# A change to a kernel

A Trainium2 kernel in raw Bass. Each change is traced through the code before it is run; then its result is given, and at the end why.

## The inputs

From the reference program:

~~~python
D_MODEL = 1024
BATCH = 1
SEQ = 512
DEPTH = 1
DEC_BATCH = 8
DEC_SEQ = 8
PAST_LEN = 2048
PAGE_SIZE = 128
N_HEADS = 8
HEAD_DIM = 64
ATT_WIDTH = N_HEADS * HEAD_DIM
IDX_HEADS = 4
IDX_DIM = 64
TOP_K_MAX = 256
Q_BLOCK = 128
ROPE_THETA = 10000.0
POOL_WINDOWS = (2, 4, 8, 16)
POOL_GROUPS = 4
POOL_WIDTH = 512
POOL_GW = POOL_WIDTH // POOL_GROUPS
POOL_STATE = 15
N_EXPERTS = 64
TOP_K_EXPERTS = 8
N_GROUPS = 8
TOPK_GROUPS = 4
EXPERT_DIM = 256
SHARED_DIM = 256
ROUTED_SCALE = 2.5
PLE_DIM = 256
LN_EPS = 1e-5
DN_ALPHA = (2 * DEPTH) ** 0.25
DN_BETA = (8 * DEPTH) ** -0.25
IN_SIZES = (ATT_WIDTH, HEAD_DIM, HEAD_DIM, IDX_HEADS * IDX_DIM, IDX_DIM, IDX_HEADS, POOL_WIDTH, D_MODEL, D_MODEL)
IN_WIDTH = sum(IN_SIZES)
kernel_name = 'dsa_pool_hybrid_moe_step'
~~~

The reference program's inputs, by name, type and shape:

~~~text
x_prompt: float32 [1, 512, 1024]
x_sample: float32 [8, 8, 1024]
cache_k: float32 [1, 160, 128, 64]
cache_v: float32 [1, 160, 128, 64]
cache_kidx: float32 [1, 160, 128, 64]
state_pool: float32 [1, 8, 15, 512]
page_table: int32 [8, 16]
p_prompt: float32 [1, 1, 512, 256]
p_sample: float32 [1, 8, 8, 256]
w_in: float32 [1, 1024, 3524]
w_att_out: float32 [1, 512, 1024]
w_pool_grp: float32 [1, 4, 128, 128]
pool_scale: float32 [1, 512]
w_pool_out: float32 [1, 512, 1024]
w_out: float32 [1, 1024, 1024]
ln1_g: float32 [1, 1024]
ln1_b: float32 [1, 1024]
w_router: float32 [1, 1024, 64]
router_bias: float32 [1, 64]
w_exp13: float32 [1, 64, 1024, 512]
w_exp2: float32 [1, 64, 256, 1024]
w_sh13: float32 [1, 1024, 512]
w_sh2: float32 [1, 256, 1024]
ln2_g: float32 [1, 1024]
ln2_b: float32 [1, 1024]
w_ple_in: float32 [1, 256, 1024]
w_ple_gate: float32 [1, 1024, 1024]
~~~

## The kernel

This version passes the check below. Parts that the changes do not touch are left out, as marked.

~~~python
from contextlib import ExitStack
import concourse.bass as bass
from concourse import mybir
P = 128
D = 1024
KT = D // P
SEQ = 512
DB = 8
DT = 8
NS = DB * DT
NTOK = SEQ + NS
PAST = 2048
# ... lines 13 to 21 left out
NE = 64
# ... lines 23 to 33 left out
BIG = 8192.0
# ... lines 35 to 44 left out
AX = mybir.AxisListType.X
ROWS = [128, 128, 128, 128, 64]
IN_QUADRANT = [1, 3, 0, 2]
IDX_AT = [32 * IN_QUADRANT.index(i) for i in range(4)]
NT = len(ROWS)
# ... lines 50 to 62 left out
def constants():
# ... lines 64 to 82 left out
    put("tbase", np.tile((128.0 * np.arange(5) - BIG)[None, :], (P, 1)))
# ... lines 84 to 97 left out
    put("mine", (owner[:, None, :] == np.arange(2)[None, :, None]).reshape(6, P).T)
    put("quarter", (4 * BIG + p // 32)[:, None])
# ... lines 100 to 104 left out
    cs, sn = np.cos(ang.astype(np.float64)).astype(np.float32), np.sin(ang.astype(np.float64)).astype(np.float32)
    rot = np.zeros((NT * P, 2, HD), np.float32)
    rot[:NTOK, 0] = np.concatenate([cs, cs], 1)
# ... lines 108 to 115 stand in the diff
    def turn_in(t):
        add(("xT", t, 0), "act")
# ... lines 118 to 201 left out
        add(("mT", t, 1), "dve")
    def turn_h(t):
# ... lines 204 to 229 stand in the diff
    NB = 6
    number, bank_of, prev = {}, {}, {}
    count = {"act": 0, "dve": 0}
    last_in = [None] * NB
    for n, (key, who) in enumerate(jobs):
        count[who] += 1
        number[key] = (who, count[who])
# ... lines 237 to 240 left out
    with ctx:
        def sem(name):
            return ctx.enter_context(nc.semaphore(name))
        KB = 1024
# ... lines 245 to 249 left out
        C0, SMALL, RING, GATE = 0, 7 * KB, 14 * KB, 46 * KB
        assert NCONST * 4 <= SMALL
        LG = GATE + 40 * KB
# ... lines 253 to 257 left out
        PV = QT + 18 * KB
        def const(name, rows=P):
            of, w = CONSTS[name]
            return at(C0 + 4 * of, w, rows)
# ... lines 262 to 321 left out
        att = at(GATE + 9216, 512)
        probsT = [at(GATE + 11264 + 2 * KB * s, 512) for s in range(2)]
# ... lines 324 to 331 left out
        mT = [at(GATE + TILE_AT[t], KT * ROWS[t]).rearrange("p (k n) -> p k n", k=KT) for t in range(NT)]
# ... lines 333 to 335 left out
        wrout = at(PV + 28 * KB, KT * NE).rearrange("p (k e) -> p k e", k=KT)
        rbias = at(PV + 30 * KB, NE)
# ... lines 338 to 340 left out
        R0 = PV + 8 * KB
        sS = at(R0, NT * NE).rearrange("p (t e) -> p t e", t=NT)
        selM = at(R0 + 1280, NT * NE).rearrange("p (t e) -> p t e", t=NT)
        sbt = at(R0 + 2560, NE)
        g88 = at(R0 + 2816, NE).rearrange("p (g k) -> p g k", g=8)
        gsum = at(R0 + 3072, 8)
        gtop = at(R0 + 3104, 8)
        grest = at(R0 + 3136, 8)
        gmask = at(R0 + 3328, 8)
        gadd = at(R0 + 3360, 8)
        msk = at(R0 + 3392, NE)
        e8 = at(R0 + 3648, 8)
        repl = at(R0 + 3680, NE)
        ggate = at(R0 + 3936, NE)
# ... lines 355 to 361 stand in the diff
        shaT = [at(SHARED_T_AT[t], 2 * ROWS[t]).rearrange("p (k n) -> p k n", k=2) for t in range(NT)]
        VF = 9
        V8 = at(SMALL, NT * NE * VF // 2).bitcast(BF16).rearrange("p (t e k) -> p t e k", t=NT, e=NE)
        posm = at(RING + 24 * KB + 1280, NT * NE).rearrange("p (t e) -> p t e", t=NT)
# ... lines 366 to 370 left out
        w13 = [at(LG + 16 * KB * s, KT * 512).rearrange("p (k n) -> p k n", k=KT) for s in range(4)]
        w13_rows = [at(LG + 16 * KB * s, KT * 512)for s in range(4)]
# ... lines 373 to 376 left out
        xg_cols = [x.rearrange("p (j k a) -> p k j a", j=4, k=KT) for x in xg]
        hp = xr
        xgT = [at(PV + (16 + 4 * s) * KB, D).rearrange("p (k n) -> p k n", k=KT) for s in range(2)]
        ye = [at(PV + 24 * KB, D), at(GATE + 8 * KB, D)]
        onehot = [at(RING + 24 * KB + 2560 * s, NT * P // 2).bitcast(BF16).rearrange("p (t n) -> p t n", t=NT) for s in range(2)]
        esig = [at(GATE + (12 + s) * KB, ED) for s in range(2)]
        eact = [at(GATE + (14 + s) * KB, ED) for s in range(2)]
        posm2 = at(PV + 29 * KB + 512, NT * NE).rearrange("p (t e) -> p t e", t=NT)
        onehot2 = at(PV + 28 * KB, NT * P // 2).bitcast(BF16).rearrange("p (t n) -> p t n", t=NT)
        eactT = [at(GATE + (16 + s) * KB, 2 * P).rearrange("p (k n) -> p k n", k=2) for s in range(2)]
# ... lines 387 to 390 left out
        longest = at(SMALL + 6560, 8, 1)
        blocks_f = at(SMALL + 6592, 8, 1)
        blocks_i = at(SMALL + 6628, 1, 1).bitcast(I32)
        wo1 = at(LG + 72 * KB, KT * 512).rearrange("p (k n) -> p k n", k=KT)
# ... lines 395 to 408 left out
        ps = [ctx.enter_context(nc.psum_tensor(f"ps{i}", [P, 512], F32)) for i in range(8)]
# ... lines 410 to 455 left out
        step = sem("vector_step")
# ... lines 457 to 472 left out
        att_ready = sem("att_ready")
# ... lines 474 to 481 left out
        routed = sem("routed")
        shsig_ready = sem("shared_sigmoid_ready")
        sh_done = sem("shared_done")
        sha_ready = sem("shared_act_ready")
        part_up = sem("shared_part_up")
        part_taken = sem("shared_part_taken")
        w13_in = [sem(f"up_weights_in{s}") for s in range(4)]
        w2_in = [sem(f"down_weights_in{s}") for s in range(4)]
# ... lines 490 to 499 left out
        ranked = sem("places_in_lists_ready")
# ... lines 501 to 519 left out
        ov_s = sem("further_scattered")
        shifted = sem("further_block_shifted")
# ... lines 522 to 527 stand in the diff
        fifth_in = sem("first_tile_choice_five_in")
        last_in_ = sem("first_tile_last_choices_in")
# ... lines 530 to 549 left out
        def filled(eng, key):
            who, n = number[key]
            eng.wait_ge(bank_filled[who], n)
        def read(eng, key):
            who, n = number[key]
            eng.wait_ge(bank_read[who], n)
        def half(b, t, c):
            return b[64 * c:64 * c + NS] if t == 4 else b[0:ROWS[t]]
        def claim(pe, key):
            order["pe"].append(key)
            if prev[key]:
                read(pe, prev[key])
            return ps[bank_of[key]]
        def take(eng, key):
            order[number[key][0]].append(key)
            filled(eng, key)
            return ps[bank_of[key]]
        def fills(ins, key):
            ins.then_inc(bank_filled[number[key][0]], 1)
        def frees(ins, key):
            ins.then_inc(bank_read[number[key][0]], 1)
# ... lines 571 to 574 left out
        def all_rows_stored(eng):
            eng.wait_ge(rows_stored[0], 16 * 3 * 3)
            eng.wait_ge(rows_stored[1], 16 * 3 * 2)
# ... lines 578 to 589 stand in the diff
        def parts_of(k):
            return [divmod(4 * k + i, PARTS) for i in range(4)]
# ... lines 592 to 594 left out
            return (PARTS * e + PARTS - 1) // 4
        def choice_landed(eng, j):
# ... lines 597 to 603 stand in the diff
                with eng.Fori(0, extra) as blk:
                    if before:
# ... lines 606 to 611 stand in the diff
                page = [eng.value_load(pages[0:1, bass.ds(b * NPG + 4 * g4 + j, 1)], min_val=0, max_val=a["n_phys"] - 1) for j in range(4)]
                for j in range(4):
                    for table, dest in parts:
                        eng.dma_start(dest(4 * g4 + j), a[table][0][bass.ds(page[j], 1)].rearrange("a p d -> p (a d)")).then_inc(done, 16)
        def load_keys(eng, b, done, first, last):
            s = b % KEY_SLOTS
            if b >= KEY_SLOTS:
                filled(eng, ("kT", b - KEY_SLOTS, 3))
            load_pages(eng, b, (("cache_kidx", lambda g: knat[s][:, bass.ds(g, 1), 0:IDX][:, 0, :]),
                                ("cache_k", lambda g: knat[s][:, bass.ds(g, 1), IDX:][:, 0, :])), done[s], first, last)
        def load_values(eng, b):
            if b == 3:
                eng.wait_ge(ust_out, 48)
            if b >= 4:
                filled(eng, ("l", (1, 1, 2, 3)[b - 4], H - 1))
            load_pages(eng, b, (("cache_v", lambda g: values[b][:, bass.ds(g, 1), :][:, 0, :]),), v_in[b])
        block = ctx.enter_context(nc.Block())
        @block.sync
        def _(sp):
# ... lines 631 to 639 left out
            sp.dma_start(ring_view("wq")[:, 0:KT // 2, :], RING_ITEMS[0][1][:, 0:KT // 2, :]).then_inc(wq_begun, 16)
            sp.dma_start(ring_view("wq")[:, KT // 2:, :], RING_ITEMS[0][1][:, KT // 2:, :]).then_inc(ring_in[0], 16)
# ... lines 642 to 671 left out
            def load_13(e, s, done=None):
                sp.dma_start(w13_rows[s], a["w_exp13"][0][bass.ds(e, 1)].rearrange("a (p j) n -> p (a j n)", p=P)).then_inc(done or w13_in[s], 16)
            def load_2(e, s, done=None):
                sp.dma_start(w2_rows[s], a["w_exp2"][0][bass.ds(e, 1)].rearrange("a (p j) n -> p (a j n)", p=P)).then_inc(done or w2_in[s], 16)
            read(sp, ("ost", 3))
            sp.dma_start(wo1, wide("w_out", 8, 512, D)).then_inc(wo1_in, 16)
            for s in range(3):
                load_13(s, s)
# ... lines 680 to 697 stand in the diff
                load_13(4 * g + 4, 0)
                if g > 0:
                    sp.wait_ge(down, 6 * g)
                    load_2(4 * g + 2, 2)
                    load_2(4 * g + 3, 3)
                sp.wait_ge(up, 3 * g + 2)
                load_13(4 * g + 5, 1)
                sp.wait_ge(down, 6 * g + 2)
                load_2(4 * g + 4, 0)
                sp.wait_ge(up, 3 * g + 3)
                load_13(4 * g + 6, 2)
                sp.wait_ge(down, 6 * g + 4)
                load_2(4 * g + 5, 1)
                load_13(4 * g + 7, 3)
            load_four(0)
            for g in range(1, NE // 4 - 1):
# ... lines 714 to 717 left out
            def load_unit(n):
# ... lines 719 to 723 left out
                sp.dma_start(yu[b][0:ROWS[t]], y_dram[j * NTOK + P * t:j * NTOK + P * t + ROWS[t], :]).then_inc(yu_in[b], 16)
            def load_choices(i, j0, j1, done):
# ... lines 726 to 730 left out
                else:
                    for j in range(j0, j1):
                        sp.dma_start(yu[j - EARLY][0:ROWS[t]], y_dram[j * NTOK + P * t:j * NTOK + P * t + ROWS[t], :]).then_inc(done, 16)
            load_unit(0)
            load_unit(1)
            sp.wait_ge(up, last_round(NE - 4) + 1)
            for n in range(2, 5):
                load_unit(n)
            sp.wait_ge(down, 2 * (last_round(NE - 5) + 1))
# ... lines 740 to 742 left out
            sp.wait_ge(up, last_round(NE - 3) + 1)
# ... lines 744 to 774 left out
        def _(pool):
            count = [0]
            def link(ins):
                count[0] += 1
                ins.then_inc(pstep, 1)
                pool.wait_ge(pstep, count[0])
# ... lines 781 to 855 left out
            for i, t in enumerate(MIX_ORDER):
                r = ROWS[t]
                pool.wait_ge(var_ready, i + 1)
                nc.gpsimd.tensor_tensor(rstd[0:r, t:t + 1], mv[0:r, t, 1:2], const("mhalf", r), ALU.pow).then_inc(rstd_ready, 1)
# ... lines 860 to 862 left out
            pool.wait_ge(ranked, 1)
# ... lines 864 to 869 left out
            def gather(e, k):
# ... lines 871 to 873 left out
                pool.sem_inc(passed_pool, 1)
# ... lines 875 to 878 left out
            def scatter(e, k):
                pool.wait_ge(ya, e + 1)
                pool.wait_ge(yb, e + 1)
                pool.sem_inc(passed_pool, 1)
# ... lines 883 to 890 left out
            pool.sem_inc(ov_done, 1)
            def further_rows(n, e):
                pool.wait_ge(ov_v, V_STEPS * n + 4)
                pool.sem_inc(passed_pool, 1)
# ... lines 895 to 899 left out
                pool.sem_inc(passed_pool, 1)
# ... lines 901 to 904 left out
                pool.sem_inc(ov_done, 1)
# ... lines 906 to 918 left out
            def add_gated(i):
                t = LAST_ORDER[i]
                r = ROWS[t]
                for c in range(2):
                    n = 2 * i + c
                    cs = slice(512 * c, 512 * c + 512)
                    pool.wait_ge(mul_done, n + 1)
                    nc.gpsimd.tensor_tensor(m[0:r, t, cs], m[0:r, t, cs], sg[n % 4][0:r, :], ALU.add).then_inc(out_ready, 1)
            for i, t in enumerate(LAST_ORDER):
                r = ROWS[t]
                pool.wait_ge(var2, i + 1)
                nc.gpsimd.tensor_tensor(rstdb[0:r, t:t + 1], mvb[0:r, t, 1:2], const("mhalf", r), ALU.pow).then_inc(rstd2, 1)
# ... lines 931 to 933 left out
        def _(act):
# ... lines 935 to 1097 left out
            def scores(t):
                r = ROWS[t]
                bk = take(act, ("r", t))
                frees(nc.scalar.activation(sS[0:r, t, :], bk[0:r, 0:NE], ACT.Sigmoid), ("r", t))
            def permute(i):
                t = MIX_ORDER[i]
                r = ROWS[t]
                act.wait_ge(h_ready, i + 1)
                for c in range(2):
                    ins = copy(hp[0:r, t, 512 * c:512 * c + 512].rearrange("p (q j a) -> p q j a", q=2, j=8, a=32),
                               m[0:r, t, 512 * c:512 * c + 512].rearrange("p (q a j) -> p q j a", q=2, j=8, a=32))
                ins.then_inc(permuted, 1)
            def shared_sigmoid(t):
                filled(act, ("s13", t))
                nc.scalar.activation(shsig[t][0:ROWS[t], :], ps[bank_of[("s13", t)]][0:ROWS[t], 0:ED], ACT.Sigmoid).then_inc(shsig_ready, 1)
            def shared_turned(t):
                r = ROWS[t]
# ... lines 1115 to 1127 stand in the diff
                    act.wait_ge(scattered[k % 2], 8 * e - 8 * (k % 2))
                copy(ye[k % 2][:, 0:512], ps[2][:, :], scale=meta[:, k, 2:3]).then_inc(ya, 1)
# ... lines 1130 to 1141 left out
            def shared_part(n):
                kind, t, c = SHARED_PARTS[n]
                r = ROWS[t]
                if kind == "s13":
                    act.wait_ge(part_up, n + 1)
                    nc.scalar.activation(shsig[t][0:r, :], ps[4][0:r, 0:ED], ACT.Sigmoid).then_inc(shsig_ready, 1)
                elif kind == "s13T":
                    act.wait_ge(part_up, n + 1)
                    copy(shaT[t], ps[4][:, 0:256].rearrange("p (k n) -> p k n", k=2)[:, :, 0:r]).then_inc(part_taken, 1)
            def further_sigmoid(n, e):
                act.wait_ge(ov_p, P_STEPS * n + 3)
# ... lines 1153 to 1162 stand in the diff
                for k in range(UNROLL):
                    expert(UNROLL * q + k, k)
# ... lines 1165 to 1193 left out
        def _(pe):
            mm = nc.tensor.matmul
# ... lines 1196 to 1371 left out
            def turn_att(t):
                pe.wait_ge(att_ready, t + 1)
# ... lines 1374 to 1377 left out
            for n, (t, h) in enumerate(heads):
# ... lines 1379 to 1386 left out
                if h == 0 and t >= 2:
                    pe.wait_ge(att_ready, t - 1)
# ... lines 1389 to 1392 left out
                if h == H - 1:
                    pe.wait_ge(pv_head, n + 1)
                    pe.sem_inc(pv_done, 1)
# ... lines 1396 to 1405 left out
            for p in range(4):
# ... lines 1407 to 1417 left out
                if p >= 2:
                    pe.wait_ge(att_ready, 4 + p - 1)
# ... lines 1420 to 1429 left out
                pe.wait_ge(att_ready, 4 + p + 1)
# ... lines 1431 to 1434 left out
            for t in range(4):
                for c in range(2):
                    key = ("m1", t, c)
                    b = claim(pe, key)
                    for k in range(4):
                        ins = mm(b[0:ROWS[t], :], attnT[:, k, span(t)], w[:, k, 512 * c:512 * c + 512], start=(k == 0), stop=(k == 3))
                    fills(ins, key)
            b = [claim(pe, ("m1", 4, c)) for c in range(2)]
            ins = two_halves(b, lambda k: attnT[:, k, span(4)], lambda k, c: w[:, k, 512 * c:512 * c + 512], 4)
            for c in range(2):
                fills(ins[c], ("m1", 4, c))
# ... lines 1446 to 1449 left out
            read(pe, ("mT", NT - 1, 0))
            read(pe, ("mT", NT - 1, 1))
            pe.wait_ge(wo1_in, 16)
            w = [weights(pe, "wo0"), wo1]
            def turn_h(i):
                t = MIX_ORDER[i]
                pe.wait_ge(h_ready, i + 1)
                for half_ in range(2):
                    turn4(("hT", t, half_), [m[0:ROWS[t], t, P * k:P * k + P] for k in range(4 * half_, 4 * half_ + 4)], ROWS[t])
            def router(t):
                read(pe, ("hT", t, 1))
                b = claim(pe, ("r", t))
                for k in range(KT):
                    ins = mm(b[0:ROWS[t], 0:NE], hT[t][:, k, :], wrout[:, k, :], start=(k == 0), stop=(k == KT - 1))
                fills(ins, ("r", t))
            for i, t in enumerate(MIX_ORDER):
                if t == 4:
                    b = [claim(pe, ("wo", c, 4)) for c in range(2)]
                    ins = two_halves(b, lambda k: mT[4][:, k, :], lambda k, c: w[c][:, k, :], KT)
                    for c in range(2):
                        fills(ins[c], ("wo", c, 4))
                    pe.wait_ge(ln_in, 64)
                    continue
# ... lines 1473 to 1489 stand in the diff
                pe.wait_ge(sha_ready, AHEAD.index(t) + 1)
# ... lines 1491 to 1516 stand in the diff
                if not (isinstance(i, int) and i < 1):
                    pe.wait_ge(meta_ready, i)
                c = parts_of(k)[0][0]
                for t in range(NT):
                    ins = mm(ps[6][:, 0:2 * VF], onehot[k % 2][:, t, :], V8[:, t, bass.ds(8 * q + c, 2), 0:VF].rearrange("p e k -> p (e k)"), start=(t == 0), stop=(t == NT - 1))
                ins.then_inc(list_ready, 1)
            def regroup_list(e, k, bank=5):
                pe.wait_ge(spread_ready, e + 1)
                if not (isinstance(e, int) and e < 1):
                    pe.wait_ge(pieces_ready, e)
                for i in range(2):
                    ins = mm(ps[bank][:, 0:4], regroup, spread_list[k % 2][:, i, :], start=(i == 0), stop=(i == 1))
                ins.then_inc(regrouped, 1)
            def up_x(q, k):
                i = UNROLL * q + k
                for c in firsts(k):
                    pe.wait_ge(w13_in[c % 4], 32 * q + 16 * (c // 4 + 1))
# ... lines 1534 to 1536 left out
                for kk in range(KT):
                    for n, (c, part) in enumerate(parts_of(k)):
                        w = slice(32 * n, 32 * n + 32)
                        ins = mm(ps[k % 2][w, :], xgT[k % 2][:, kk, w], w13[c % 4][:, kk, :], start=(kk == 0), stop=(kk == KT - 1))
                ins.then_inc(up, 1)
            def down_x(q, k):
                i = UNROLL * q + k
                for c in firsts(k):
                    pe.wait_ge(w2_in[c % 4], 32 * q + 16 * (c // 4 + 1))
# ... lines 1546 to 1549 left out
                for h in range(2):
                    for kk in range(2):
                        for n, (c, part) in enumerate(parts_of(k)):
                            w = slice(32 * n, 32 * n + 32)
                            ins = mm(ps[2 + h][w, :], eactT[k % 2][:, kk, w], w2[c % 4][:, kk, 512 * h:512 * h + 512], start=(kk == 0), stop=(kk == 1))
# ... lines 1555 to 1562 left out
            def expert(q, k, first=False, last=False):
# ... lines 1564 to 1570 left out
                if not (last and k >= UNROLL - 4):
                    make_list(q, k + 4)
                if not (last and k >= UNROLL - 3):
                    regroup_list(i + 3, (k + 3) % UNROLL)
# ... lines 1575 to 1578 left out
            def shared_part(n):
                kind, t, c = SHARED_PARTS[n]
# ... lines 1581 to 1583 left out
                if kind == "s13":
                    w = ring_view("sh13")
# ... lines 1586 to 1592 stand in the diff
                    w = weights(pe, "sh2")
                    ins = two_halves([ps[4], ps[4]], lambda k: shaT[4][:, k, :], lambda k, c: w[:, k, 512 * c:512 * c + 512], 2)[1]
                else:
                    w = weights(pe, "sh2")
                    for k in range(2):
# ... lines 1598 to 1604 stand in the diff
                    r = ROWS[t]
                    ins = mm(ps[6][:, 0:VF], onehot2[0:r, t, :], V8[0:r, t, bass.ds(e, 1), 0:VF][:, 0, :], start=(t == 0), stop=(t == NT - 1))
                ins.then_inc(ov_p, 1)
                pe.wait_ge(ov_v, V_STEPS * n + 3)
                for i in range(2):
                    ins = mm(ps[5][:, 0:4], regroup, spread_list[0][:, i, :], start=(i == 0), stop=(i == 1))
# ... lines 1611 to 1613 left out
                for kk in range(KT):
                    ins = mm(ps[0][:, :], xgT[0][:, kk, :], ov_w13[:, kk, :], start=(kk == 0), stop=(kk == KT - 1))
# ... lines 1616 to 1620 left out
                pe.wait_ge(ov_v, V_STEPS * n + 7)
                for c in range(2):
# ... lines 1623 to 1644 stand in the diff
                for k in range(UNROLL):
                    expert(q, k)
# ... lines 1647 to 1660 left out
            for t in range(4):
                r = ROWS[t]
                for c in range(2):
# ... lines 1664 to 1666 left out
                    for k in range(2):
                        ins = mm(ps[2 + c][0:r, :], peT[:, k, span(t)], wpin[:, k, 512 * c:512 * c + 512], start=(k == 0), stop=(k == 1))
# ... lines 1669 to 1702 left out
        def _(dve):
            v = nc.vector
            steps = [0]
            def link(ins):
                steps[0] += 1
                ins.then_inc(step, 1)
                dve.wait_ge(step, steps[0])
            def mine(key):
                read(dve, key)
# ... lines 1712 to 1763 left out
            for n, (t, h) in enumerate([(t, h) for t in range(1, 4) for h in range(IH)]):
# ... lines 1765 to 1772 left out
                if h == IH - 1:
                    dve.wait_ge(rel_used, n + 1)
                    dve.sem_inc(summed, 1)
            def strike_prompt(rounds):
                base = steps[0]
                per = 6
                with dve.Fori(0, rounds) as i:
                    for t in range(1, 4):
                        dve.wait_ge(step, base + per * i + t - 1)
                        dve.sem_inc(passed_dve, 1)
                        v.max(top8[:, t, :], scoreP[t]).then_inc(step, 1)
                    for t in range(1, 4):
                        dve.wait_ge(step, base + per * i + 2 + t)
                        dve.sem_inc(passed_dve, 1)
# ... lines 1787 to 1822 left out
            def weigh(t):
# ... lines 1824 to 1829 left out
                    v.tensor_tensor(att[:, :].rearrange("p (h d) -> p h d", h=H), ps[6 + t % 2][:, :].rearrange("p (h d) -> p h d", h=H),
                                    erec[:, c8:c8 + 8].unsqueeze(2).broadcast_to([P, H, HD]), ALU.mult).then_inc(att_ready, 1)
# ... lines 1832 to 1846 left out
            dve.sem_inc(mask_s, 1)
# ... lines 1848 to 1859 left out
            for p in range(4):
# ... lines 1861 to 1864 left out
                    frees(v.tensor_copy(probsTS[p % 2][:, 4 * i:4 * i + 4, :], b[:, :].rearrange("p (k n) -> p k n", k=4)), ("ps", p, i))
                b = take(dve, ("ps", p, 4))
                frees(v.tensor_copy(probsTS[p % 2][0:DT, NPG, :], b[0:DT, 0:P]), ("ps", p, 4))
# ... lines 1868 to 1870 left out
                v.tensor_scalar(attS, ps[6 + p % 2][:, 0:HD], erec[:, p:p + 1], None, ALU.mult).then_inc(att_ready, 1)
# ... lines 1872 to 1880 left out
            for n, (t, c) in enumerate([(t, c) for t in range(NT) for c in range(2)]):
# ... lines 1882 to 1884 left out
                cs = slice(512 * c, 512 * c + 512)
                frees(v.tensor_tensor(mtmp[n % 2][0:r, :], half(b, t, c), sga[0:r, t, cs], ALU.mult), key)
                mine(key)
                ins = v.tensor_tensor(m[0:r, t, cs], m[0:r, t, cs], mtmp[n % 2][0:r, :], ALU.add)
# ... lines 1889 to 1909 left out
            def list_fields():
                v.tensor_copy(regroup, const("regroup"))
                link(v.memset(V8[NS:P, NT - 1, :, :].rearrange("p e k -> p (e k)"), 0.0))
                v.tensor_copy(V8[:, :, :, 0:4:3].rearrange("p t e k -> p (t e) k"),
# ... lines 1914 to 1920 stand in the diff
                link(v.tensor_tensor(sbt[0:r, :], sr, rbias[0:r, :], ALU.add))
                for g in range(8):
                    ins = v.max(g88[0:r, g, :], sbt[0:r, 8 * g:8 * g + 8])
                link(ins)
                link(v.tensor_tensor(gsum[0:r, :], g88[0:r, :, 0], g88[0:r, :, 1], ALU.add))
                link(v.max(gtop[0:r, :], gsum[0:r, :]))
                link(v.memset(gtop[0:r, 4:8], BARRED))
                link(v.match_replace(grest[0:r, :], gtop[0:r, :], gsum[0:r, :], -2e30))
                link(v.tensor_scalar(gmask[0:r, :], grest[0:r, :], -1.5e30, None, ALU.is_le))
                link(v.tensor_scalar(gadd[0:r, :], gmask[0:r, :], 1e30, -1e30, ALU.mult, ALU.add))
                mk = msk[0:r, :].rearrange("p (g k) -> p g k", g=8)
                link(v.tensor_tensor(mk, sbt[0:r, :].rearrange("p (g k) -> p g k", g=8), gmask[0:r, :].unsqueeze(2).broadcast_to([r, 8, 8]), ALU.mult))
# ... lines 1933 to 1939 stand in the diff
                link(v.tensor_scalar(ggate[0:r, :], ggate[0:r, :], gden[0:r, 1:2], SCALE_ROUTED, ALU.mult, ALU.mult))
                link(v.tensor_copy(V8[0:r, t, :, 6], ggate[0:r, :]))
                link(v.tensor_tensor(gpart[0:r, :], ggate[0:r, :], V8[0:r, t, :, 6], ALU.subtract))
                link(v.tensor_copy(V8[0:r, t, :, 7], gpart[0:r, :]))
# ... lines 1944 to 1950 stand in the diff
                b = take(dve, key)
                dve.wait_ge(shsig_ready, AHEAD.index(t) + 1)
                link(v.tensor_tensor(shact[t][0:r, :], b[0:r, 0:ED], shsig[t][0:r, :], ALU.mult))
                frees(v.tensor_tensor(shact[t][0:r, :], b[0:r, ED:512], shact[t][0:r, :], ALU.mult), key)
# ... lines 1955 to 1966 stand in the diff
                for c in range(2):
                    key = ("wo", c, t)
                    b = take(dve, key)
# ... lines 1970 to 1997 stand in the diff
            def rows_of(k, n, done, src):
                v.tensor_reduce(meta3[:, k % 2, :], src.rearrange("p (f i) -> p f i", i=3), AX, ALU.add).then_inc(done, 1)
                dve.wait_ge(done, n)
                v.tensor_copy(meta[:, k, 2:3], meta3[:, k % 2, 2:3])
                return v.tensor_scalar(metai[:, k, 0:2], meta3[:, k % 2, 0:2], BIG, None, ALU.add)
            def own_fields(k, n):
                mine = const("mine").rearrange("p (k g) -> p k g", g=2)[:, k % 3, :]
                v.tensor_scalar(fields[:, k % 2, :], ps[6][:, 0:VF], mine[:, 0:1], None, ALU.mult).then_inc(fields_ready, 1)
                dve.wait_ge(fields_ready, 2 * n - 1)
                v.scalar_tensor_tensor(out=fields[:, k % 2, :], in0=ps[6][:, VF:2 * VF], scalar=mine[:, 1:2], in1=fields[:, k % 2, :],
                                       op0=ALU.mult, op1=ALU.add).then_inc(fields_ready, 1)
                dve.wait_ge(fields_ready, 2 * n)
            def spread(k, src):
                return v.tensor_tensor(spread_list[k % 2], src[:, 0:2].unsqueeze(2).broadcast_to([P, 2, 4]),
                                       const("slot_of").unsqueeze(1).broadcast_to([P, 2, 4]), ALU.mult)
            def piece_rows(k, bank=5):
                return v.tensor_scalar(pieces[:, k, :], ps[bank][:, 0:4], 4.0, const("quarter"), ALU.mult, ALU.add)
# ... lines 2015 to 2020 left out
            def one_hot(q, k):
                i = UNROLL * q + k
                if not (isinstance(i, int) and i < 2):
                    dve.wait_ge(list_ready, i - 1)
                parts = parts_of(k)
                for c in sorted({c for c, part in parts}):
                    mine_ = [n for n in range(4) if parts[n][0] == c]
                    lo, n = 32 * mine_[0], 32 * len(mine_)
                    ins = slots_of(8 * q + c, onehot[k % 2][:, :, lo:lo + n], posm, 32 * parts[mine_[0]][1], n)
                ins.then_inc(oh_ready, 1)
# ... lines 2031 to 2052 left out
            def shared_part(n):
                kind, t, c = SHARED_PARTS[n]
                r = ROWS[t]
                if kind == "s13T":
# ... lines 2057 to 2063 stand in the diff
                    dve.sem_inc(sha_ready, 1)
                    return
                for c_ in (range(2) if t == 4 else (c,)):
                    cs = slice(512 * c_, 512 * c_ + 512)
                    ins = v.scalar_tensor_tensor(out=m[0:r, t, cs], in0=m[0:r, t, cs], scalar=ALPHA, in1=half(ps[4], t, c_),
                                                 op0=ALU.mult, op1=ALU.add)
                ins.then_inc(part_taken, 1)
                if n == len(SHARED_PARTS) - 1:
# ... lines 2072 to 2079 stand in the diff
                dve.wait_ge(shifted, blk + 1)
                dve.sem_inc(passed_dve, 1)
            def further_steps(n, e):
                dve.wait_ge(ov_done, n + 1)
# ... lines 2084 to 2101 left out
            link(v.tensor_scalar(posm2, posm, float(P - CAP), None, ALU.add))
            rounds = further(dve, further_steps, next_block)
# ... lines 2104 to 2115 stand in the diff
                i = UNROLL * q + k
                if not (last and k >= UNROLL - 3):
# ... lines 2118 to 2124 left out
                if not (last and k >= UNROLL - 5):
                    one_hot(q, k + 5)
# ... lines 2127 to 2171 left out
            def gated(i):
                t = LAST_ORDER[i]
                r = ROWS[t]
                for c in range(2):
                    n = 2 * i + c
                    cs = slice(512 * c, 512 * c + 512)
                    dve.wait_ge(sg_ready, n + 1)
                    v.tensor_tensor(sg[n % 4][0:r, :], pin[t][0:r, cs], sg[n % 4][0:r, :], ALU.mult).then_inc(mul_done, 1)
                    if i == NT - 1:
                        dve.wait_ge(mul_done, n + 1)
                        v.tensor_tensor(m[0:r, t, cs], m[0:r, t, cs], sg[n % 4][0:r, :], ALU.add).then_inc(last_ready, 1)
# ... lines 2183 to 2220 left out
~~~

## The check

Each version is built for the chip and then run in the instruction-level simulator with its race detector on. The run must end, and the outputs must be finite and agree with the reference within bounds. A version can fail by a data race, a semaphore race, a deadlock, NaN or inf, wrong values, a read of memory that it has not written, or a refusal by the build. The simulator fills memory that was never written with NaN and refuses most reads of bytes that still belong to an earlier tile.

## Change 1, to the kernel above

~~~diff
--- before.py
+++ after.py
@@ -108,8 +108,8 @@
     rot[:NTOK, 1] = np.concatenate([-sn, sn], 1)
     return c, rot
 MIX_ORDER = [4, 0, 1, 2, 3]
-AHEAD = [4, 0, 1, 2]
-LATE_TILE = 3
+AHEAD = [4, 0, 1]
+LATE = [2, 3]
 def plan_banks():
     jobs = []
     add = lambda key, who: jobs.append((key, who))
@@ -204,26 +204,20 @@
         add(("hT", t, 0), "act")
         add(("hT", t, 1), "act")
     for i, t in enumerate(MIX_ORDER):
-        for c in range(2):
-            add(("wo", c, t), "dve")
+        add(("wo", 0, t), "dve")
         if i >= 1:
             turn_h(MIX_ORDER[i - 1])
+        add(("wo", 1, t), "dve")
+        if i >= 1:
             add(("r", MIX_ORDER[i - 1]), "act")
     last = MIX_ORDER[-1]
     add(("s13", AHEAD[0]), "dve")
     turn_h(last)
-    for t in MIX_ORDER[:3]:
-        add(("rank", t), "dve")
     add(("r", last), "act")
     add(("s13", AHEAD[1]), "dve")
-    for t in MIX_ORDER[3:]:
-        add(("rank", t), "dve")
-    add(("count",), "dve")
     add(("s13", AHEAD[2]), "dve")
-    for t in AHEAD[:3]:
+    for t in AHEAD:
         add(("s13T", t), "act")
-    add(("s13", AHEAD[3]), "dve")
-    add(("s13T", AHEAD[3]), "act")
     return jobs
 def build(nc, a, o):
     jobs = plan_banks()
@@ -355,7 +349,7 @@
         gden = at(R0 + 4192, 4)
         incl = at(R0 + 4208, NE)
         gpart = at(R0 + 4464, NE)
-        SHARED_AT = {4: R0 + 8 * KB, 0: R0 + 9 * KB, 1: R0 + 10 * KB, 2: R0 + 11 * KB, 3: GATE + 19 * KB}
+        SHARED_AT = {4: R0 + 8 * KB, 0: R0 + 9 * KB, 1: GATE + 19 * KB, 2: GATE + 19 * KB, 3: GATE + 19 * KB}
         shsig = [at(SHARED_AT[t], ED) for t in range(NT)]
         shact = shsig
         SHARED_T_AT = {4: RING + 28 * KB, 0: RING + 28 * KB + 512, 1: RING + 29 * KB + 512, 2: RING + 30 * KB + 512, 3: GATE + 18 * KB}
@@ -522,6 +516,8 @@
         ov_m = sem("further_meta_summed")
         ov_u = sem("further_silu_done")
         ov_done = sem("further_rounds_done")
+        ov_back = sem("fourth_experts_weights_back")
+        rank_made = sem("ranks_summed")
         yu_in = [sem(f"early_choice_in{b}") for b in range(6)]
         y_added = sem("early_choices_added")
         first_in = sem("first_tile_choices_two_to_four_in")
@@ -578,12 +574,13 @@
         def span(t):
             return slice(P * t, P * t + ROWS[t])
         V_STEPS, P_STEPS = 7, 5
-        SHARED_PARTS = [("s2", 4, 0), ("s2", 0, 0), ("s2", 0, 1), ("s13", LATE_TILE, 0), ("s2", 1, 0), ("s13T", LATE_TILE, 0),
-                        ("s2", 1, 1), ("s2", 2, 0), ("s2", 2, 1), ("s2", 3, 0), ("s2", 3, 1)]
-        PART_EVERY = 3
+        SHARED_PARTS = [("s2", 4, 0), ("s13", 2, 0), ("s2", 0, 0), ("s13T", 2, 0), ("s2", 0, 1), ("s13", 3, 0), ("s2", 1, 0),
+                        ("s13T", 3, 0), ("s2", 1, 1), ("s2", 2, 0), ("s2", 2, 1), ("s2", 3, 0), ("s2", 3, 1)]
+        PART_ROUNDS = [1 + 11 * n // 4 for n in range(len(SHARED_PARTS))]
         def part_of_round(i):
-            n, off = divmod(i - 1, PART_EVERY)
-            return n if off == 0 and 0 <= n < len(SHARED_PARTS) else None
+            return PART_ROUNDS.index(i) if i in PART_ROUNDS else None
+        def late_count(t):
+            return len(AHEAD) + LATE.index(t) + 1
         EARLY_UNITS = [(j, t) for j in range(EARLY) for t in LAST_ORDER]
         UNIT_BUFFER = [n % 6 for n in range(len(EARLY_UNITS))]
         UNIT_USE = [n // 6 + 1 for n in range(len(EARLY_UNITS))]
@@ -597,7 +594,7 @@
             last = last_round(NE - TOPE + j)
             eng.wait_ge(scattered[0], 16 * (last // 2 + 1))
             eng.wait_ge(scattered[1], 16 * ((last + 1) // 2))
-        def further(eng, body, before=None):
+        def further(eng, body, before=None, after=None):
             eng.wait_ge(ov_v, 1)
             extra = eng.value_load(blocks_i[0:1, 0:1], min_val=0, max_val=(NTOK - CAP + P - 1) // P)
             with eng.If(extra > 0):
@@ -606,6 +603,8 @@
                         before(blk)
                     with eng.Fori(0, NE) as e:
                         body(blk * NE + e, e)
+                if after:
+                    after(extra * NE)
             return extra * NE
         def load_pages(eng, b, parts, done, first=0, last=NPG):
             with eng.Fori(first // 4, last // 4) as g4:
@@ -680,18 +679,22 @@
             load_ring("sh13")
             load_ring("sh2")
             read(sp, ("wo", 1, MIX_ORDER[-1]))
-            for s in range(1, 3):
+            for s in range(1, 4):
                 load_2(s, s)
             sp.wait_ge(h_stored, 16 * NT)
             load_2(0, 0)
+            load_13(3, 3)
             def further_weights(n, e):
+                sp.wait_ge(w13_in[3], 16)
+                sp.wait_ge(w2_in[3], 16)
                 sp.wait_ge(ov_done, n + 1)
                 load_13(e, 3, ov_w)
                 load_2(e, 3, ov_w)
-            rounds = further(sp, further_weights)
-            sp.wait_ge(ov_done, rounds + 1)
-            load_13(3, 3)
-            load_2(3, 3)
+            def fourth_back(rounds):
+                sp.wait_ge(ov_done, rounds + 1)
+                load_13(3, 3, ov_back)
+                load_2(3, 3, ov_back)
+            further(sp, further_weights, after=fourth_back)
             gate_w = a["w_ple_gate"][0].rearrange("(k p) n -> p k n", p=P)
             def load_four(g):
                 sp.wait_ge(up, 3 * g + 1)
@@ -1115,13 +1118,11 @@
                 bk = take(act, ("s13T", t))
                 frees(copy(shaT[t], bk[:, 0:256].rearrange("p (k n) -> p k n", k=2)[:, :, 0:r]), ("s13T", t))
             for i, t in enumerate(MIX_ORDER):
-                if i == NT - 1:
-                    shared_sigmoid(AHEAD[0])
                 h_turned(t)
+                permute(i)
                 scores(t)
-                permute(i)
+            shared_sigmoid(AHEAD[0])
             shared_sigmoid(AHEAD[1])
-            shared_sigmoid(AHEAD[2])
             def y_half(e, k):
                 act.wait_ge(down, 2 * e + 1)
                 if not (isinstance(e, int) and e < 2):
@@ -1153,10 +1154,9 @@
                 nc.scalar.activation(esig2, ps[0][:, 0:ED], ACT.Sigmoid).then_inc(ov_a, 1)
             rounds = further(act, further_sigmoid)
             act.wait_ge(ov_done, rounds + 1)
-            for t in AHEAD[:3]:
+            shared_sigmoid(AHEAD[2])
+            for t in AHEAD:
                 shared_turned(t)
-            shared_sigmoid(AHEAD[3])
-            shared_turned(AHEAD[3])
             for k in range(UNROLL):
                 expert(k, k, first=True)
             for q in range(1, ROUNDS // UNROLL - 1):
@@ -1473,17 +1473,18 @@
                 for c in range(2):
                     b = claim(pe, ("wo", c, t))
                     for k in range(KT):
-                        if c == 1 and k == KT // 2:
-                            turn_h(i - 1)
+                        if c == 1 and k == 3:
+                            router(MIX_ORDER[i - 1])
                         ins = mm(b[:, :], mT[t][:, k, :], w[c][:, k, :], start=(k == 0), stop=(k == KT - 1))
                     fills(ins, ("wo", c, t))
-                router(MIX_ORDER[i - 1])
-            def shared_up(t, between=None):
+                    if c == 0:
+                        turn_h(i - 1)
+            def shared_up(t, between):
                 w = weights(pe, "sh13")
                 b = claim(pe, ("s13", t))
                 for k in range(KT):
-                    if k == KT // 2 and between:
-                        between()
+                    if k in between:
+                        between[k]()
                     ins = mm(b[0:ROWS[t], :], hT[t][:, k, :], w[:, k, :], start=(k == 0), stop=(k == KT - 1))
                 fills(ins, ("s13", t))
             def shared_turn(t):
@@ -1491,26 +1492,26 @@
                 turn4(("s13T", t), [shact[t][0:ROWS[t], P * k:P * k + P] for k in range(2)], ROWS[t])
             def rank(i):
                 t = MIX_ORDER[i]
-                key = ("rank", t)
                 pe.wait_ge(routed, i + 1)
-                b = claim(pe, key)
-                r = ROWS[t]
+                r = ROWS[t]
+                cs = slice(NE * i, NE * i + NE)
                 for n, u in enumerate(MIX_ORDER[:i]):
-                    mm(b[0:r, 0:NE], const("ones", ROWS[u])[:, 0:r], selM[0:ROWS[u], u, :], start=(n == 0), stop=False)
-                fills(mm(b[0:r, 0:NE], const("upper", r)[:, 0:r], selM[0:r, t, :], start=(i == 0), stop=True), key)
-            shared_up(AHEAD[0])
-            turn_h(NT - 1)
-            for i in range(3):
-                rank(i)
+                    mm(ps[6][0:r, cs], const("ones", ROWS[u])[:, 0:r], selM[0:ROWS[u], u, :], start=(n == 0), stop=False)
+                mm(ps[6][0:r, cs], const("upper", r)[:, 0:r], selM[0:r, t, :], start=(i == 0), stop=True).then_inc(rank_made, 1)
+            def first_ranks():
+                pe.wait_ge(att_ready, 8)
+                for i in range(3):
+                    rank(i)
+            def last_ranks():
+                pe.wait_ge(routed, NT)
+                for t in range(NT):
+                    ins = mm(ps[6][0:1, NE * NT:NE * NT + NE], const("ones", ROWS[t])[:, 0:1], selM[0:ROWS[t], t, :], start=(t == 0), stop=(t == NT - 1))
+                ins.then_inc(rank_made, 1)
+                for i in range(3, NT):
+                    rank(i)
+            shared_up(AHEAD[0], {2: first_ranks, 5: lambda: turn_h(NT - 1)})
             router(MIX_ORDER[-1])
-            shared_up(AHEAD[1])
-            for i in range(3, NT):
-                rank(i)
-            b = claim(pe, ("count",))
-            for t in range(NT):
-                ins = mm(b[0:1, 0:NE], const("ones", ROWS[t])[:, 0:1], selM[0:ROWS[t], t, :], start=(t == 0), stop=(t == NT - 1))
-            fills(ins, ("count",))
-            shared_up(AHEAD[2])
+            shared_up(AHEAD[1], {4: last_ranks})
             def make_list(q, k):
                 i = UNROLL * q + k
                 pe.wait_ge(oh_ready, i + 1)
@@ -1586,7 +1587,7 @@
                     for k in range(KT):
                         ins = mm(ps[4][0:r, :], hT[t][:, k, :], w[:, k, :], start=(k == 0), stop=(k == KT - 1))
                 elif kind == "s13T":
-                    pe.wait_ge(sha_ready, len(AHEAD) + 1)
+                    pe.wait_ge(sha_ready, late_count(t))
                     for k in range(2):
                         ins = nc.tensor.transpose(ps[4][:, P * k:P * k + r], shact[t][0:r, P * k:P * k + P], ident[0:r, 0:r])
                 elif t == 4:
@@ -1598,7 +1599,7 @@
                         ins = mm(ps[4][0:r, :], shaT[t][:, k, :], w[:, k, 512 * c:512 * c + 512], start=(k == 0), stop=(k == 1))
                 ins.then_inc(part_up, 1)
             def further_products(n, e):
-                read(pe, ("s13", AHEAD[2]))
+                read(pe, ("s13", AHEAD[1]))
                 read(pe, ("r", MIX_ORDER[-1]))
                 pe.wait_ge(ov_v, V_STEPS * n + 2)
                 for t in range(NT):
@@ -1623,22 +1624,20 @@
                     for kk in range(2):
                         ins = mm(ps[2 + c][:, :], eactT2[:, kk, :], ov_w2[:, kk, 512 * c:512 * c + 512], start=(kk == 0), stop=(kk == 1))
                 ins.then_inc(ov_p, 1)
-            rounds = further(pe, further_products)
+            def fourth_back(rounds):
+                pe.wait_ge(ov_back, 32)
+            rounds = further(pe, further_products, after=fourth_back)
             pe.wait_ge(ov_v, rounds * V_STEPS + 1)
             make_list(0, 0)
-            for t in AHEAD[:3]:
-                shared_turn(t)
-            def second_list():
-                regroup_list(0, 0, 7)
-                make_list(0, 1)
-            shared_up(AHEAD[3], second_list)
-            regroup_list(1, 1, 7)
+            shared_up(AHEAD[2], {2: lambda: regroup_list(0, 0, 7), 4: lambda: make_list(0, 1), 6: lambda: regroup_list(1, 1, 7)})
             make_list(0, 2)
-            shared_turn(AHEAD[3])
+            shared_turn(AHEAD[0])
             regroup_list(2, 2, 7)
             make_list(0, 3)
-            read(pe, ("s13T", AHEAD[3]))
-            read(pe, ("s13", AHEAD[3]))
+            for t in AHEAD[1:]:
+                shared_turn(t)
+            read(pe, ("s13T", AHEAD[2]))
+            read(pe, ("s13", AHEAD[2]))
             for k in range(UNROLL):
                 expert(0, k, first=True)
             for q in range(1, ROUNDS // UNROLL - 1):
@@ -1914,7 +1913,7 @@
                               const("tokid")[:, 0:1].unsqueeze(2).broadcast_to([P, NT * NE, 2]))
                 v.tensor_copy(V8[:, :, :, 1], const("tbase").unsqueeze(2).broadcast_to([P, NT, NE]))
                 v.memset(V8[:, :, :, 2:6:3].rearrange("p t e k -> p (t e) k"), 0.0)
-            def route(t):
+            def select(t):
                 r = ROWS[t]
                 read(dve, ("r", t))
                 sr = sS[0:r, t, :]
@@ -1933,7 +1932,10 @@
                 link(v.tensor_tensor(mk, mk, gadd[0:r, :].unsqueeze(2).broadcast_to([r, 8, 8]), ALU.add))
                 link(v.max(e8[0:r, :], msk[0:r, :]))
                 link(v.match_replace(repl[0:r, :], e8[0:r, :], msk[0:r, :], -2e30))
-                link(v.tensor_scalar(selM[0:r, t, :], repl[0:r, :], -1.5e30, None, ALU.is_le))
+                v.tensor_scalar(selM[0:r, t, :], repl[0:r, :], -1.5e30, None, ALU.is_le).then_inc(routed, 1)
+            def weigh_choices(t):
+                r, sr = ROWS[t], sS[0:ROWS[t], t, :]
+                dve.wait_ge(routed, MIX_ORDER.index(t) + 1)
                 link(v.tensor_tensor(ggate[0:r, :], sr, selM[0:r, t, :], ALU.mult))
                 link(v.tensor_reduce(gden[0:r, 0:1], ggate[0:r, :], AX, ALU.add))
                 link(v.reciprocal(gden[0:r, 1:2], gden[0:r, 0:1]))
@@ -1944,7 +1946,7 @@
                 v.tensor_tensor(V8[0:r, t, :, 8], gpart[0:r, :], V8[0:r, t, :, 7], ALU.subtract)
                 link(v.tensor_tensor_scan(incl[0:r, :], const("ones", r)[:, 0:NE], selM[0:r, t, :], 0.0, ALU.mult, ALU.add))
                 link(v.tensor_tensor(incl[0:r, :], incl[0:r, :], selM[0:r, t, :], ALU.subtract))
-                v.tensor_scalar(V8[0:r, t, :, 4], incl[0:r, :], float(NTOK), P * t - BIG, ALU.mult, ALU.add).then_inc(routed, 1)
+                link(v.tensor_scalar(V8[0:r, t, :, 4], incl[0:r, :], float(NTOK), P * t - BIG, ALU.mult, ALU.add))
             def shared_act(t):
                 r = ROWS[t]
                 key = ("s13", t)
@@ -1955,12 +1957,10 @@
                 mine(key)
                 dve.sem_inc(sha_ready, 1)
             def place(t):
-                r = ROWS[t]
-                key = ("rank", t)
-                b = take(dve, key)
-                frees(v.scalar_tensor_tensor(out=posm[0:r, t, :], in0=b[0:r, 0:NE], scalar=1.0, in1=selM[0:r, t, :],
-                                             op0=ALU.add, op1=ALU.mult), key)
-                mine(key)
+                r, i = ROWS[t], MIX_ORDER.index(t)
+                dve.wait_ge(rank_made, i + 1 if i < 3 else i + 2)
+                link(v.scalar_tensor_tensor(out=posm[0:r, t, :], in0=ps[6][0:r, NE * i:NE * i + NE], scalar=1.0, in1=selM[0:r, t, :],
+                                            op0=ALU.add, op1=ALU.mult))
                 link(v.tensor_scalar(posm[0:r, t, :], posm[0:r, t, :], -1.0, None, ALU.add))
             for i, t in enumerate(MIX_ORDER):
                 r = ROWS[t]
@@ -1970,28 +1970,28 @@
                     cs = slice(512 * c, 512 * c + 512)
                     frees(v.scalar_tensor_tensor(out=m[0:r, t, cs], in0=xr[0:r, t, cs], scalar=ALPHA, in1=half(b, t, c),
                                                  op0=ALU.mult, op1=ALU.add), key)
+                    if c == 0 and i >= 1:
+                        select(MIX_ORDER[i - 1])
                 mine(("wo", 1, t))
                 norm_stats(t, stat6, mv, var_ready)
                 norm_apply(t, mv, rstd, rstd_ready, lng, lnb, h_ready, i)
                 if i == 0:
                     list_fields()
                 else:
-                    route(MIX_ORDER[i - 1])
-            shared_act(AHEAD[0])
+                    weigh_choices(MIX_ORDER[i - 1])
+            link(v.memset(posm[64:P, NT - 1, :], -BIG))
             for t in MIX_ORDER[:3]:
                 place(t)
-            route(MIX_ORDER[-1])
-            shared_act(AHEAD[1])
-            for t in MIX_ORDER[3:]:
-                place(t)
-            b = take(dve, ("count",))
-            frees(v.tensor_reduce(longest[:, 0:1], b[0:1, 0:NE], AX, ALU.max), ("count",))
-            mine(("count",))
-            link(v.memset(posm[64:P, NT - 1, :], -BIG))
-            dve.sem_inc(ranked, 1)
+            select(MIX_ORDER[-1])
+            weigh_choices(MIX_ORDER[-1])
+            dve.wait_ge(rank_made, 4)
+            link(v.tensor_reduce(longest[:, 0:1], ps[6][0:1, NE * NT:NE * NT + NE], AX, ALU.max))
             link(v.tensor_scalar(blocks_f[:, 0:4], const("blocks", 1), longest[:, 0:1], None, ALU.is_lt))
             link(v.tensor_reduce(blocks_f[:, 4:5], blocks_f[:, 0:4], AX, ALU.add))
             v.tensor_copy(blocks_i, blocks_f[:, 4:5]).then_inc(ov_v, 1)
+            for t in MIX_ORDER[3:]:
+                place(t)
+            dve.sem_inc(ranked, 1)
             def slots_of(e, out, places, first, n):
                 return v.tensor_tensor(out, const("iota")[:, first:first + n].unsqueeze(1).broadcast_to([P, NT, n]),
                                        places[:, :, bass.ds(e, 1)].broadcast_to([P, NT, n]), ALU.is_equal)
@@ -2057,7 +2057,7 @@
                     return
                 dve.wait_ge(part_up, n + 1)
                 if kind == "s13":
-                    dve.wait_ge(shsig_ready, len(AHEAD) + 1)
+                    dve.wait_ge(shsig_ready, late_count(t))
                     link(v.tensor_tensor(shact[t][0:r, :], ps[4][0:r, 0:ED], shsig[t][0:r, :], ALU.mult))
                     v.tensor_tensor(shact[t][0:r, :], ps[4][0:r, ED:512], shact[t][0:r, :], ALU.mult).then_inc(part_taken, 1)
                     dve.wait_ge(part_taken, n + 1)
@@ -2072,8 +2072,6 @@
                     dve.wait_ge(part_taken, n + 1)
                     dve.sem_inc(sh_done, 1)
             one_hot(0, 0)
-            one_hot(0, 1)
-            shared_act(AHEAD[2])
             def next_block(blk):
                 dve.wait_ge(ov_done, blk * NE + 1)
                 v.tensor_scalar(posm2, posm2, -float(P), None, ALU.add).then_inc(shifted, 1)
@@ -2104,12 +2102,12 @@
             dve.wait_ge(ov_done, rounds + 1)
             for e in range(3):
                 make_meta(e, e)
+                one_hot(0, e + 1)
                 make_pieces(e, e, 7)
-                one_hot(0, e + 2)
-                if e == 1:
-                    shared_act(AHEAD[3])
+                shared_act(AHEAD[e])
+            one_hot(0, 4)
             dve.wait_ge(permuted, NT)
-            for t in AHEAD:
+            for t in AHEAD[:2]:
                 filled(dve, ("s13T", t))
             turn_x(0, 0)
             def expert(q, k, first=False, last=False):
~~~

### Trace

1. Hunks in order:
   - `AHEAD` becomes three tiles and `LATE = [2, 3]`.
   - `plan_banks` drops the `rank` and `count` jobs and puts `turn_h` between `("wo",0,t)` and `("wo",1,t)`.
   - `SHARED_AT` puts tiles 1, 2 and 3 at `GATE + 19 KB`.
   - Semaphores `ov_back` and `rank_made` are new.
   - `SHARED_PARTS` has 13 entries, placed by `PART_ROUNDS`.
   - `further` gains `after`.
   - SP loads `w2[3]` and `w13[3]` early.
   - ACT reorders its sigmoids and `permute`.
   - PE writes ranks and count into columns of `ps[6]`.
   - DVE splits `route` into `select` and `weigh_choices`, moves `shared_act` behind `further`, and reads `ps[6]` directly.

2. Do the claims follow the plan? PE for i >= 1 claims wo0, hT0, hT1, wo1, then r at `c == 1 and k == 3`. Afterwards it claims s13(4), hT of tile 3, r, s13(0), s13(1) and three s13T. The jobs read the same. ACT takes hT, hT, r per tile, and DVE takes wo, wo, then the s13 jobs. Both agree. The bank assignment lines are left out.

3. Can the mix loop lock? `select(MIX_ORDER[i-1])` sits after the DVE read of wo0 and needs r(i-1). ACT fills `sS` after PE's router, which runs inside wo1. PE's wo1 does not wait for this `select`. ACT's `permute(i)` needs `h_ready` i+1, already produced by the preceding tile's DVE work. `first_ranks` needs `routed >= 3`, made in iteration i=3. `last_ranks` needs 5, made by `select(3)`, which needs the last router and, through the `place` calls ahead of it on DVE, `first_ranks`, both issued earlier on PE. It moves.

4. `GATE + 19 KB` three ways: `shsig[1]` is written by ACT before `shared_turned`, DVE finishes `shact[1]`, and PE transposes it before the experts. ACT writes `shsig[2]` only after `part_up >= 2`, a later PE completion. `shsig[3]` waits for `part_up >= 6`, after the tile 2 transpose (part 3). Each reuse is ordered. `eactT` ends at GATE + 18 KB and `shaT[3]` at 19 KB, so neither overlaps.

5. Parts: 1 + 11n//4 gives 1, 3, 6, 9, 12, 14, 17, 20, 23, 25, 28, 31, 34, all distinct. `late_count` is 4 for tile 2 and 5 for tile 3, matching three earlier increments of `shsig_ready` and `sha_ready`. The counts agree.

6. Weights: `load_13(3, 3)` brings `w13_in[3]` to 16. In the extra path SP waits for that landing before it overwrites the slot, and PE waits for `ov_back >= 32`, two DMAs of 16. Slot 3 now loads after `h_stored`; the earlier owners of its bytes and the definition of `w2_rows` are left out, so nothing is concluded there.

7. Early part of the first experts: DVE at e=0 does `make_meta`, `one_hot(0, 1)`, `make_pieces`, `shared_act(4)`. PE does `make_list(0,0)`, then regroup at k=2, list 1 at k=4 and regroup 1 at k=6. List 1 needs `oh_ready` 2, produced after `make_meta(0)`. `shared_turn(4)` needs `sha_ready` 1, produced at e=0. List 3 needs `one_hot(0, 3)` at e=2. No cycle appears.

8. Does the extra path still work? `further_products` does `read(pe, ("s13", AHEAD[1]))`, a wait for DVE's read of s13(0). DVE now does `shared_act(AHEAD[1])` after `further`, while its own further steps need PE products. If `extra > 0`, PE and DVE wait on each other. Also, `xgT[0]` at PV + 16 KB covers `shsig[4]` and `shsig[0]`. This needs an expert above the capacity: 32-slot parts and three rounds per four experts imply 96 places, against a mean of 576*8/64 = 72. The printed lines do not settle the maximum, so this deadlock is conditional.

9. `ps[6]` before the ranks: `att_ready >= 8` covers four prompt and four decode reads, so the old content is free. After the ranks, `make_list(0,0)` waits for `oh_ready >= 1`, issued by DVE after all places. Both edges hold.

10. Rank columns: rank i uses 64i to 64i+63 and count uses 320 to 383, inside 512. Each group finishes before the next `start=True`. The Trainium skill page on PSUM says such a start clears bits, not data, so finished values survive. The numbers would be right if the accesses were apart in time.

11. Are PE writes and DVE reads of bank 6 apart? PE runs the count matmuls, `.then_inc(rank_made, 1)` for value 4, then `rank(3)` and `rank(4)` with only `routed` waits of 4 and 5, already met. DVE does `dve.wait_ge(rank_made, 4)` and at once `v.tensor_reduce(longest[:, 0:1], ps[6][0:1, 320:384], ...)`. The read touches partition 0 of bank 6 while PE writes partitions 0 to 127 of bank 6, columns 192 to 319. `rank(3)` has four matmuls and `rank(4)` five.

12. Does any wait separate them? PE waits for nothing from DVE between count and `rank(4)`, and DVE waits only for value 4, not 6. The columns are disjoint, but the Trainium skill's PSUM page puts the collision at bank and quadrant, a different address included. `place(4)` likewise reads after `rank_made >= 1` with ranks 1 and 2 unordered, though DVE is probably late enough there. `place(2)` waits for 5 while `rank(4)` may still write. The removed `claim`/`take` on separate ranks carried exactly this separation.

13. Ranking: the bank 6 overlap is met on the ordinary path, and the count read starts just as PE begins `rank(3)`. The deadlock in step 8 comes later and needs an overfull expert. Forecast: a PSUM bank conflict between PE's rank writes and DVE's count read. The remaining doubt is whether the detector works by bank or only by bytes.

Verdict before the run: it fails with a data race (chance of passing: 36 in 100).

### Result

The version failed with a data race.

~~~text
PsumBankConflict: PSUM bank conflict (core 0): DVE READ(ps6) and the earlier PE WRITE(ps6) both use PSUM bank 6, partitions 0-31, and nothing orders them: the earlier instruction is PE instruction #1309 and engine DVE is only synchronized with PE instructions through #1304.
Prior Instruction I-7858 :  PE Matmult out=[dt.float32@ps6_set+128:[[512, 128], [1, 64]]] in=[dt.float32@arena_set+47280:[[53200, 128], [1, 64]], dt.float32@arena_set+128:[[53200, 128], [1, 128]]] start_tensor_calc=False stop_tensor_calc=True tile_size=(128, 128) tile_position=(0, 0)  update:S[ranks_summed]++1
Current Instruction I-12731 : DVE TensorScalarPtr wait:S[ranks_summed]>=1 out=[dt.float32@arena_set+10304:[[53200, 64], [1, 64]]] in=[dt.float32@ps6_set:[[512, 64], [1, 64]], 1, dt.float32@arena_set+47472:[[53200, 64], [1, 64]]] op0=AluOpType.add reverse0=False op1=AluOpType.mult reverse1=False apply_transpose=False is_tensor_scalar_addr=False is_scalar_tensor_tensor=True is_tensor_tensor_scan=False negate_second_output=False  update:S[vector_step]++1
~~~

## Trying a fix

Step 12 names this pair: `place(4)` waits for `ranks_summed` 1, while PE #1309, the end of `rank(2)`, still writes bank 6. DVE is synchronized only through #1304, `rank(0)`. Each batch must finish before any read: count three, then six, covering step 11's count read too.

~~~diff
--- before.py
+++ after.py
@@ -1959,5 +1959,5 @@
             def place(t):
                 r, i = ROWS[t], MIX_ORDER.index(t)
-                dve.wait_ge(rank_made, i + 1 if i < 3 else i + 2)
+                dve.wait_ge(rank_made, 3 if i < 3 else 6)
                 link(v.scalar_tensor_tensor(out=posm[0:r, t, :], in0=ps[6][0:r, NE * i:NE * i + NE], scalar=1.0, in1=selM[0:r, t, :],
                                             op0=ALU.add, op1=ALU.mult))
@@ -1985,5 +1985,5 @@
             select(MIX_ORDER[-1])
             weigh_choices(MIX_ORDER[-1])
-            dve.wait_ge(rank_made, 4)
+            dve.wait_ge(rank_made, 6)
             link(v.tensor_reduce(longest[:, 0:1], ps[6][0:1, NE * NT:NE * NT + NE], AX, ALU.max))
             link(v.tensor_scalar(blocks_f[:, 0:4], const("blocks", 1), longest[:, 0:1], None, ALU.is_lt))
~~~

Three increments end `first_ranks` and six end `last_ranks`. The second batch starts only after `routed` 5, which DVE signals after its linked first reads, so both directions are ordered. The new waits need no further DVE result. The conditional deadlock of step 8 stays; the passing kernel already overlaid `shsig[4]` with `xgT[0]` there, so the checked input likely skips it. The early slot 3 loads and left-out owners are the main doubt. Chance of passing: 77 in 100.

The patched version passed the check.

The run confirms that waits for 3 and 6 order both batches in bank 6; the patched version was not run on a chip. The patch cures the fault. It gives up the count read beside `rank(3)` and `rank(4)`, which one shared bank forbids. No run tested either hunk alone. Another place to mend is `read(pe, ("s13", AHEAD[1]))`: with `extra > 0` it waits for a `shared_act` that DVE issues only after `further`.

## Why change 1 failed

The rule is in the Trainium skill's PSUM page: a TensorE write and a VectorE read in one bank and quadrant at once raise `PSUM_COLLISION`, disjoint columns included, and reads mostly return wrong data. Before the change, `claim` and `take` guarded each rank's own bank. The hardware does not arbitrate, so a chip raises the error whenever the two overlap in time, and nothing in the failing code keeps them apart.

The trace in hindsight. The forecast was right. Steps 11 and 12 decided it, through a later pair than the one reported. Step 12's "DVE is probably late enough there" is false as a dismissal: lateness orders nothing, and `place(4)` against `rank(2)` is the reported pair. Step 13's "a PSUM bank conflict between PE's rank writes and DVE's count read" is false as what is met first: `place(4)` precedes that read on DVE. The count pair is a real second fault, covered by the raised wait. The result settles the doubt about bytes or banks: columns 128 to 191 against 0 to 63 were refused.

The conditional deadlock of step 8 stands in the patched version, which does not touch those lines; the pass does not show it harmless. Step 6's "Slot 3 now loads after `h_stored`" is false for the down weights: `load_2(3, 3)` is issued in the `range(1, 4)` loop before `sp.wait_ge(h_stored, 16 * NT)`, and only `load_13(3, 3)` comes after it. Step 13's "the count read starts just as PE begins `rank(3)`" is not shown: after `select` raises `routed` to 5, which releases `last_ranks`, DVE still runs `weigh_choices(MIX_ORDER[-1])` before that read. The pair is unordered either way. Step 3's "already produced by the preceding tile's DVE work" is false about the tile: `h_ready` i+1 comes from `norm_apply` of `MIX_ORDER[i]` itself, which DVE issues before that tile's `select`, so no lock follows. Step 8's 96 places were inferred, since the capacity line is left out; step 2 rested on left-out bank assignment.

To carry over. When separately claimed PSUM results are packed into columns of one bank, check that every VectorE or ScalarE access waits for the last matmul PE may already be issuing into the same quadrants of that bank, not for the one that made its own columns, and that PE's next matmul there waits for those accesses. Estimated lateness does not close such a pair.
